# A change to a kernel

A Trainium2 kernel in raw Bass. Each change is traced through the code before it is run; then its result is given, and at the end why.

## The inputs

From the reference program:

~~~python
D_MODEL = 1024
BATCH = 1
SEQ = 256
DEPTH = 1
DEC_BATCH = 8
DEC_SEQ = 4
PAST_LEN = 1024
PAGE_SIZE = 128
MIX_W = D_MODEL
POOL_W = MIX_W // 2
POOL_WINDOWS = (2, 4, 8, 16)
N_POOL_GROUPS = 4
POOL_GW = POOL_W // N_POOL_GROUPS
POOL_STATE = 15
ATT_W = MIX_W - POOL_W
HEAD_DIM = 128
N_HEADS = ATT_W // HEAD_DIM
IDX_HEADS = 8
IDX_DIM = 64
TOPK_MAX = 256
ROPE_THETA = 10000.0
Q_BLOCK = 128
N_KEYS = 128
N_EXPERTS = N_KEYS * N_KEYS
PEER_HEADS = 8
PEER_TOPK = 16
PEER_QDIM = 256
PEER_HALF = PEER_QDIM // 2
PEER_BLOCK = 128
EPS = 1e-6
SPLIT_SIZES = (POOL_W, N_HEADS * HEAD_DIM, HEAD_DIM, HEAD_DIM, IDX_HEADS * IDX_DIM, IDX_DIM, IDX_HEADS)
IN_W = POOL_W + N_HEADS * HEAD_DIM + 2 * HEAD_DIM + IDX_HEADS * IDX_DIM + IDX_DIM + IDX_HEADS
kernel_name = "hybrid_pool_dsa_peer_step"
_drawn_inputs = setup_inputs
def setup_inputs(seed: int = 0) -> dict:
    key = jax.random.key(seed)
    ks = jax.random.split(key, 24)
    f32 = jnp.float32
    n_pages = PAST_LEN // PAGE_SIZE
    n_used = DEC_BATCH * n_pages
    n_pool = (n_used * 5 + 3) // 4
    nrm = lambda k, shape, s: jax.random.normal(k, shape, f32) * s
    perm = jax.random.permutation(ks[0], n_pool)[:n_used]
    return {
        "x_prompt": nrm(ks[1], (BATCH, SEQ, D_MODEL), 1.0),
        "x_sample": nrm(ks[2], (DEC_BATCH, DEC_SEQ, D_MODEL), 1.0),
        "cache_k": nrm(ks[3], (DEPTH, n_pool, PAGE_SIZE, HEAD_DIM), 1.0),
        "cache_v": nrm(ks[4], (DEPTH, n_pool, PAGE_SIZE, HEAD_DIM), 1.0),
        "cache_ik": nrm(ks[5], (DEPTH, n_pool, PAGE_SIZE, IDX_DIM), 1.0),
        "state_pool": nrm(ks[6], (DEPTH, DEC_BATCH, POOL_STATE, POOL_W), 1.0),
        "page_table": perm.reshape(DEC_BATCH, n_pages).astype(jnp.int32),
        "norm1_g": 1.0 + nrm(ks[7], (DEPTH, D_MODEL), 0.02),
        "w_in": nrm(ks[8], (DEPTH, D_MODEL, IN_W), D_MODEL ** -0.5),
        "q_norm_g": 1.0 + nrm(ks[9], (DEPTH, HEAD_DIM), 0.02),
        "k_norm_g": 1.0 + nrm(ks[10], (DEPTH, HEAD_DIM), 0.02),
        "w_pool": nrm(ks[11], (DEPTH, N_POOL_GROUPS, POOL_GW, POOL_GW), POOL_GW ** -0.5),
        "pool_scale": 1.0 + nrm(ks[12], (DEPTH, POOL_W), 0.1),
        "w_o": nrm(ks[13], (DEPTH, MIX_W, D_MODEL), MIX_W ** -0.5),
        "norm2_g": 1.0 + nrm(ks[14], (DEPTH, D_MODEL), 0.02),
        "w_pq": nrm(ks[15], (DEPTH, D_MODEL, PEER_HEADS * PEER_QDIM), D_MODEL ** -0.5),
        "sub_keys": nrm(ks[16], (DEPTH, PEER_HEADS, 2, N_KEYS, PEER_HALF), PEER_HALF ** -0.5),
        "expert_u": nrm(ks[17], (DEPTH, N_EXPERTS, D_MODEL), D_MODEL ** -0.5),
        "expert_v": nrm(ks[18], (DEPTH, N_EXPERTS, D_MODEL), 0.35),
    }
def setup_inputs(seed=0):
    import zlib
    import numpy as np
    out = dict(_drawn_inputs(seed))
    spreads = {}
    factors = {'q_norm_g': 5.968, 'norm2_g': 2.8}
    for name, (base, spread) in spreads.items():
        noise = np.random.default_rng([zlib.crc32(name.encode()), seed]).standard_normal(out[name].shape)
        drawn = base * np.exp(spread * noise) if base else spread * noise
        out[name] = __import__('jax').numpy.asarray(drawn.astype(out[name].dtype))
    for name, factor in factors.items():
        out[name] = (out[name] * factor).astype(out[name].dtype)
    return out
~~~

## The kernel

This version passes the check below. Parts that the changes do not touch are left out, as marked.

~~~python
from contextlib import ExitStack
import numpy as np
import concourse.bass as bass
from concourse import mybir
ALU = mybir.AluOpType
ACT = mybir.ActivationFunctionType
AX = mybir.AxisListType.X
F32 = mybir.dt.float32
F32R = mybir.dt.float32r
BF16 = mybir.dt.bfloat16
I32 = mybir.dt.int32
U32 = mybir.dt.uint32
P = 128
BANK = 512
EPS = 1e-6
THETA = 10000.0
NEG = -1e30
TAKEN = -3e38
WINDOWS = (2, 4, 8, 16)
def shape_constants(SEQ, DB, DS, PAST, NH, HD, IH, ID, NST):
    NT = SEQ + DB * DS
    pos = np.concatenate([np.arange(SEQ), np.tile(PAST + np.arange(DS), DB)]).astype(np.float32)
    tabs = []
    for dim in (HD, ID):
        half = dim // 2
# ... lines 26 to 29 left out
    NW = len(WINDOWS)
    band = np.zeros((SEQ, NW, SEQ), np.float32)
    band_state = np.zeros((DB * NST, NW, DB * DS), np.float32)
    band_new = np.zeros((DB * DS, NW, DB * DS), np.float32)
# ... lines 34 to 46 left out
    causal = np.where(np.arange(SEQ)[None, :] <= np.arange(SEQ)[:, None], 0.0, NEG).astype(np.float32)
# ... lines 48 to 50 left out
    for g in range(DB // 4):
        for j in range(4):
            for h in range(IH):
# ... lines 54 to 57 left out
    iota = np.tile(np.arange(P, dtype=np.float32)[None], (P, 1))
    return dict(c_rope=rope, c_band=band, c_band_state=band_state, c_band_new=band_new, c_causal=causal,
                c_causal_new=causal_new, c_fold=fold, c_own=own, c_ident=np.eye(P, dtype=np.float32), c_iota=iota)
class Named(dict):
    def __init__(self, nc, ctx):
        self.nc, self.ctx = nc, ctx
    def __missing__(self, name):
# ... lines 65 to 71 stand in the diff
    DB, NPG = page_table.shape
    SEQ = k_prompt.shape[2]
    DS = k_sample.shape[2]
    D = x_t.shape[0] * x_t.shape[1]
    HD, PAGE = cache_kt.shape[2:]
    ID = cache_ikt.shape[2]
    NPOOL = cache_kt.shape[1]
    PAST = NPG * PAGE
    NST, PW = state_pool.shape[2:]
    NG = w_pool.shape[1]
# ... lines 82 to 88 stand in the diff
    NS = DB * DS
    NT = SEQ + NS
    TILES = ((0, P), (P, P), (SEQ, NS))
    KEYS = PAST + DS
    KSEL_P = min(256, SEQ // 4)
    KSEL_S = min(256, KEYS // 4)
    SC = float(HD) ** -0.5
    RSLOTS = 2 * RH
    O_Q, O_K = PW, PW + NH * HD
    O_V = O_K + HD
# ... lines 99 to 104 stand in the diff
    psum = ctx.enter_context(nc.psum_tensor("psum", [P, 8, BANK], F32))
    base = (nc.sbuf_base + 63) // 64 * 64
    WORDS = (nc.sbuf_usable_end // 4) - base // 4 - 8
    high = [0]
    def at(name, off, shape, dt=F32):
        n = int(np.prod(shape[1:])) * (2 if dt == BF16 else 4)
        assert off * 4 + n <= WORDS * 4, (name, off, n, WORDS)
        high[0] = max(high[0], off * 4 + n)
        return nc.alloc_sbuf_tensor_at(name, shape, dt, offset=base + off * 4)
    cur = [0]
    def take(name, shape, dt=F32):
        n = (int(np.prod(shape[1:])) * (2 if dt == BF16 else 4) + 31) // 32 * 8
        t = at(name, cur[0], shape, dt)
        cur[0] += n
        return t
    ident = take("ident", [P, P])
    iota16 = take("iota16", [P, P], BF16)
    gains = take("gains", [P, 2 * KC + NG])
# ... lines 123 to 126 left out
    small = take("small", [P, 64])
    top8 = take("top8", [P, 8])
    F0 = cur[0]
    kT = take("kT", [P, DB, PAST])
# ... lines 131 to 152 stand in the diff
    diag1 = at("diag1", cur[0], [P, IH, P])
    prob_p = take("prob_p", [P, NH, SEQ])
    sr_s = at("sr_s", cur[0], [P, 4, NK])
    probT = take("probT", [P, NPG, P])
    ys_rows = take("ys_rows", [P, 2, HD])
    wo_rows = take("wo_rows", [P, 2, P])
    assert cur[0] <= Z0
    cur[0] = Z0
    z = take("z", [P, 3, IN_W])
    keysT = take("keysT", [P, RSLOTS, NK])
    A1 = cur[0]
    iqT = at("iqT", A1, [P, IH // 2, SEQ])
    ikT_p = at("ikT_p", A1 + IH // 2 * SEQ, [P, SEQ])
    sq2 = at("sq2", A1, [P, KC, NT])
    h2 = take("h2", [P, KC, NT])
    xT = take("xT", [P, KC, NT])
    D0 = cur[0]
    dT = take("dT", [P, NG, NT])
# ... lines 171 to 178 stand in the diff
    rel_s = take("rel_s", [P, 2, KEYS])
    bias_s = at("bias_s", cur[0], [NS, KEYS], BF16)
    score_s = take("score_s", [NS, KEYS])
    work_s = take("work_s", [NS, KEYS])
    qkT = take("qkT", [P, NH + 1, NT])
    fold16 = take("fold16", [NS, 2, P], BF16)
    assert cur[0] <= F0 + NK * NT + 8 * D
    cur[0] = F0 + NK * NT + 8 * D
    q_s = take("q_s", [P, DB, 8, DS])
    iq_s = take("iq_s", [64, DB, IH, DS])
    q_ring = at("q_ring", cur[0], [P, 2, SEQ])
    fold = take("fold", [NS, 2, P])
# ... lines 191 to 198 left out
    cur[0] = F0 + NK * NT + 10 * D
# ... lines 200 to 206 left out
    cur[0] = F0 + NK * NT + 10 * D + 2 * KC * NT
# ... lines 208 to 214 left out
    cur[0] = T0
# ... lines 216 to 220 left out
    cur[0] = Z0 + 2 * RSLOTS * NK
# ... lines 222 to 225 left out
    cur[0] = D0
# ... lines 227 to 230 left out
    cur[0] = F0
# ... lines 232 to 252 left out
    S = Named(nc, ctx)
    w_slice_in = [ctx.enter_context(nc.semaphore(f"w_slice_in{i}")) for i in range(SLICES)]
    w_in_ring = [ctx.enter_context(nc.semaphore(f"w_in_ring{i}")) for i in range(RING)]
    def bc(ap, axis, n):
        a = ap.unsqueeze(axis)
        shape = list(a.shape)
        shape[axis] = n
        return a.to_broadcast(shape)
# ... lines 261 to 266 stand in the diff
    EXP_AT = 28
    SLOT_BANKS = (7, 6, 1)
    SLOTS_AT = 36
# ... lines 270 to 273 left out
    assert G_AT % RING == 0 and G_END % RING == 0 and G_END <= NU - RING
    v_rows = expert_v.rearrange("a (n p) d -> (a n) p d", p=P)
    gain_loads = [(pages[0:1, :], page_table.rearrange("b n -> (b n)").unsqueeze(0)), (gains[:, :], gain_cols)]
    early_loads = [
        (rope[0:NS, 2, :], c_rope[SEQ:NT, :]), (rope[:, 0:2, :], c_rope[0:SEQ, :].rearrange("(t p) c -> p t c", p=P)),
        (fold[:], c_fold), (causal_new[:], c_causal_new), (own[:], c_own), (iota[:], c_iota),
# ... lines 280 to 291 stand in the diff
            pg = [eng.value_load(pages[0:1, bass.ds(4 * i + (first + u), 1)], min_val=0, max_val=NPOOL - 1)
                  for u in range(4)]
            for u in range(4):
                eng.dma_start(dst[:, bass.ds((4 * i + (first + u)) * width, width)],
                              cache[0, bass.ds(pg[u], 1), :, :].rearrange("a p d -> (a p) d")).then_inc(sem, 16)
    def ik_loads(eng, first, n, sem="ik_in"):
        page_loads(eng, first, cache_ikt, ikT[:].rearrange("p b k -> p (b k)"), PAGE, S[sem], n)
    def weighed(k):
        return min(NB * (k + 1), NT)
    def rs_copy(act, copy, q4):
        act.wait_ge(S["rs_psum"], 4 * q4 + 4)
        for t in range(2):
            a = copy(sr[:, t, 4 * q4:4 * q4 + 4, :].rearrange("p a b -> p (a b)"), psum[:, 4 + t, :])
        a.then_inc(S["rs_copied"], 1)
    with nc.Block() as block:
        @block.sync
        def _(sp):
            for k in range(0, KC, 2):
# ... lines 310 to 316 stand in the diff
            sp.dma_start(pool_sample[0, :, 0:NST - DS, :], state_pool[0, :, DS:NST, :]).then_inc(S["out_done"], 16)
            Q_PQ, Q_SAMPLE = KC, KC + RSLOTS
            def load_slice(q):
                old = q - SLICES
                if old >= Q_SAMPLE:
                    sp.wait_ge(S["rq_s_psum"], (old - Q_SAMPLE) // 4 + 1)
                elif old >= Q_PQ:
                    sp.wait_ge(S["rq_psum"], old - Q_PQ + 1)
                elif old >= 4:
                    sp.wait_ge(S["wo_psum"], 2 * (old - 4) + 2)
                elif old >= 0:
                    sp.wait_ge(S["wo_half"], old + 1)
                src = w_o_half[q] if q < Q_PQ else w_pq_cols[(q - Q_PQ) % RSLOTS]
                sp.dma_start(w_slice[:, q % SLICES], src).then_inc(w_slice_in[q % SLICES], 16)
# ... lines 331 to 344 stand in the diff
            sp.wait_ge(S["rope_done"], 3)
            sp.wait_ge(S["idx_rope_done"], 3)
            for outs, col, w in ((( k_prompt, k_sample), O_K, HD), ((v_prompt, v_sample), O_V, HD),
                                 ((ik_prompt, ik_sample), O_IK, ID)):
                for t, (t0, n) in enumerate(TILES):
                    dst = outs[0][0, 0, t0:t0 + n, :] if t < 2 else outs[1][0].rearrange("b s d -> (b s) d")
                    sp.dma_start(dst, z[0:n, t, col:col + w]).then_inc(S["rows_out"], 16)
            sp.dma_start(pool_prompt[0, 0], z[P - NST:P, 1, 0:PW]).then_inc(S["rows_out"], 16)
            for b in range(DB):
                sp.dma_start(pool_sample[0, b, NST - DS:NST, :], z[b * DS:(b + 1) * DS, 2, 0:PW]
# ... lines 355 to 357 left out
            sp.wait_ge(S["log_g_done"], 2)
            for i in range(4):
                load_slice(14 + i)
                for q in (2 * i, 2 * i + 1):
                    sp.dma_start(w_o_sb[:, q].rearrange("p a k j -> p (a k) j"), w_o_half[q]).then_inc(S["w_o_in"], 16)
# ... lines 363 to 370 left out
            sp.wait_ge(S["wo_s_psum"], 1)
# ... lines 372 to 375 left out
            for n in range(FRONT):
                sp.wait_ge(S["prod_done"], n + 1)
# ... lines 378 to 382 left out
                if n == 11:
                    sp.dma_start(x1_save, xT[:]).then_inc(S["x1_saved"], 16)
            with sp.Fori(FRONT // RING + 1, NU // RING) as m:
                for s in range(RING):
                    sp.wait_ge(S["prod_done"], RING * m + (s - RING + 1))
                    load_u(RING * m + s, s)
            with sp.Fori(0, NU // RING) as m:
                for s in range(RING):
                    sp.wait_ge(S["prod_done"], RING * m + (NU + s - RING + 1))
                    load_v(RING * m + s, s)
            sp.dma_start(x_res[:], x1_save).then_inc(S["x_res_in"], 16)
            for c in range(0, KC, 2):
                sp.wait_ge(S["y_added"], c + 2)
                sp.dma_start(y_t[:, c:c + 2, :], x_res[:, c:c + 2, :]).then_inc(S["out_done"], 16)
            sp.wait_ge(S["out_done"], 16 * (1 + KC // 2))
        @block.tensor
        def _(pe):
            def tr(out, in_):
                n = in_.shape[0]
                return pe.transpose(out, in_, ident[0:n, 0:n])
            pe.wait_ge(S["ones_set"], 1)
            for c in range(KC):
                pe.wait_ge(S["sq_ready"], c + 1)
                mm = pe.matmul(psum[:, 4, 0:NT], ones[:, :], sq[:, c, :], start=(c == 0), stop=(c == KC - 1))
# ... lines 407 to 427 stand in the diff
                for i in range(2):
                    mm = z_unit(i, k)
                    if k == KC - 1:
                        mm.then_inc(S["zp_done"], 1)
            def scores_s(g, q, keys, new, banks):
                for lo, w, bank in ((0, BANK, banks[0]), (BANK, BANK, banks[1]), (PAST, DS, banks[2])):
                    for j in range(4):
                        k = new(4 * g + j) if lo == PAST else keys(4 * g + j)[:, lo:lo + w]
                        mm = pe.matmul(psum[32 * j:32 * j + 32, bank, 0:w],
                                       q[:, 4 * g + j].rearrange("p h s -> p (h s)"), k, start=True, stop=True,
                                       skip_group_check=True, tile_position=(0, 32 * j))
# ... lines 439 to 449 left out
            tr(psum[:, 3, c0 + NH * n:c0 + (NH + 1) * n], z[0:n, 2, O_K:O_K + HD]).then_inc(S["heads_s_psum"], 1)
# ... lines 451 to 459 left out
            for g in range(2):
                if g:
                    pe.wait_ge(S["idx_s_relu"], 1)
                scores_s(g, iq_s, lambda b: ikT[:, b, :], lambda b: ik_new[:, b * DS:(b + 1) * DS],
                         (0, 1, 2)).then_inc(S["idx_g_done"], 1)
# ... lines 465 to 473 left out
            def prompt_heads(t):
                n = P
                pe.wait_ge(S["rope_done"], t + 2)
                pe.wait_ge(S["idx_rope_done"], t + 2)
                for h in range(NH):
                    tr(psum[:, 0, h * n:(h + 1) * n], z[:, t, O_Q + h * HD:O_Q + (h + 1) * HD])
                tr(psum[:, 1, 0:n], z[:, t, O_K:O_K + HD])
                for h in range(IH // 2):
                    tr(psum[:, 2, h * n:(h + 1) * n], z[:, t, O_IQ + 2 * h * ID:O_IQ + 2 * (h + 1) * ID])
                tr(psum[0:ID, 3, 0:n], z[:, t, O_IK:O_IK + ID])
                mm = tr(psum[:, 3, n:2 * n], z[:, t, O_IK - ID:O_IK + ID])
                mm.then_inc(S["heads_psum"], 1)
# ... lines 486 to 501 stand in the diff
                mm.then_inc(S["idx_psum"], 1)
# ... lines 503 to 530 stand in the diff
                K = SPAN[t]
                for h in range(NH):
                    out = psum[:, 2, h * K:(h + 1) * K] if t == 0 else psum[:, h // 2, (h % 2) * K:(h % 2 + 1) * K]
                    pe.matmul(out, qkT[:, h, t * P:(t + 1) * P], qkT[:, NH, 0:K], start=True, stop=False)
                    mm = pe.matmul(out, ident[:, :], bias_p[:, t, 0:K], start=False, stop=True)
                mm.then_inc(S["log_p_psum"], 1)
            def prompt_probs(t):
# ... lines 538 to 540 left out
                for h in range(NH):
# ... lines 542 to 544 left out
            def prompt_values(t):
                pe.wait_ge(S["pT_copied"], t + 1)
                pe.wait_ge(S["p_exp"], 2)
                for h in range(NH):
                    for kt in range(t + 1):
                        mm = pe.matmul(psum[:, t, h * P:(h + 1) * P], z[:, kt, O_V:O_V + HD],
                                       probT[:, (1 - kt) * NH + h, :], start=(kt == 0), stop=(kt == t))
# ... lines 552 to 554 left out
            def wo_first(q):
                slice_in(q)
                for a in range(2):
                    c = CHUNKS[2 * q + a]
                    for k in range(4):
                        mm = pe.matmul(wo_bank(c), w_slice[:, q].rearrange("p (a k) j -> p a k j", a=2)[:, a, k, :],
                                       catT[:, k, 0:SEQ], start=(k == 0 and c % 2 == 0), stop=False,
                                       skip_group_check=True)
# ... lines 563 to 571 stand in the diff
            wo_first(2)
            prompt_values(0)
            prompt_probs(1)
            wo_first(3)
            prompt_values(1)
            pe.wait_ge(S["yb_copied"], 2)
            for i, c in enumerate(CHUNKS):
# ... lines 579 to 582 left out
                for k in range(4):
                    mm = pe.matmul(wo_bank(c), w_slice[:, i // 2].rearrange("p (a k) j -> p a k j", a=2)[:, i % 2, k, :],
                                   catT[:, 4 + k, 0:SEQ], start=False, stop=(k == 3), skip_group_check=True)
                mm.then_inc(S["wo_psum"], 1)
            for i, c in enumerate(CHUNKS):
                pe.wait_ge(S["sq2_ready"], i + 1)
# ... lines 589 to 595 stand in the diff
                slice_in(KC + r)
                if r == 1:
                    pe.wait_ge(S["log_s_copied"], 1)
                if r >= 2:
# ... lines 600 to 625 left out
            def sample_probs(g):
# ... lines 627 to 631 left out
                tr(psum[0:NS, 6 + g, P:2 * P], pnew[:, g, :]).then_inc(S["sT_psum"], 1)
            def sample_values(g):
                pe.wait_ge(S["v_in"], 16 * DB * NPG)
                pe.wait_ge(S["sT_copied"], g + 1)
                for n in range(-1, NPG):
                    for j in range(4):
                        rows = slice(32 * j, 32 * j + 32)
# ... lines 639 to 695 left out
            def rq_s(i):
# ... lines 697 to 700 left out
                for k in range(KC):
                    for j in range(4):
                        mm = pe.matmul(psum[32 * j:32 * j + 32, 6, 0:P], h2[:, k, SEQ:NT], w_slice[:, j, k, :],
                                       start=(k == 0), stop=(k == KC - 1), tile_position=(0, 32 * j),
                                       skip_group_check=True)
# ... lines 706 to 711 left out
            def rs_s(i):
                pe.wait_ge(S["q_tr_copied"], i + 1)
                for j in range(4):
                    mm = pe.matmul(psum[32 * i:32 * i + 32, 0, j * NK:(j + 1) * NK],
                                   q_tr[:, i % 2, 32 * j:32 * j + 32], keysT[:, 4 * i + j, :], start=True, stop=True,
                                   skip_group_check=True, tile_position=(0, 32 * i))
# ... lines 718 to 800 left out
        def _(act):
            def copy(out, in_):
                return act.activation(out, in_, ACT.Copy)
# ... lines 804 to 810 left out
            def head_root(i, n):
                act.wait_ge(S["head_var"], i + 1)
                act.activation(small[0:n, 16:16 + NH + 1], small[0:n, 8:8 + NH + 1], ACT.Sqrt
                               ).then_inc(S["head_root"], 1)
# ... lines 815 to 822 stand in the diff
                act.activation(rel_s[:, g, PAST:KEYS], psum[:, 2, 0:DS], ACT.Relu).then_inc(S["idx_s_relu"], 1)
            def copy_heads(t):
                act.wait_ge(S["heads_psum"], t + 1)
                cols = slice(t * P, (t + 1) * P)
                copy(iqT[:, :, cols], psum[:, 2, :].rearrange("p (h t) -> p h t", h=IH // 2))
                copy(ikT_p[0:ID, cols], psum[0:ID, 3, 0:P])
                copy(ikT_p[ID:P, cols], psum[ID:P, 3, P:2 * P])
                copy(qkT[:, NH, cols], psum[:, 1, 0:P])
                copy(qkT[:, 0:NH, cols], psum[:, 0, :].rearrange("p (h t) -> p h t", h=NH)).then_inc(S["heads_copied"], 1)
            copy_z(0)
            copy_z(1)
            head_root(0, NS)
# ... lines 835 to 845 left out
            copy(w_fold[:].rearrange("p a b -> p (a b)"), psum[:, 2, 0:2 * NS]).then_inc(S["w_fold_copied"], 1)
            head_root(1, P)
            copy_z(3)
            relu_s(0)
            copy_z(4)
            relu_s(1)
            act.wait_ge(S["score_s_psum"], 1)
            copy(score_s[:, 0:PAST], psum[0:NS, 0:2, :].rearrange("p a b -> p (a b)"))
            copy(score_s[:, PAST:KEYS], psum[0:NS, 2, 0:DS]).then_inc(S["score_s_copied"], 1)
            copy_z(5)
# ... lines 856 to 873 stand in the diff
                copy(dT[:, g, :], psum[:, 4 + (g + 1) % 4, 0:NT]).then_inc(S["pool_d_copied"], 1)
            for g in range(NG):
                act.wait_ge(S["pool_y_psum"], g + 1)
                act.activation(catT[:, g, :], psum[:, 4 + (g + 1) % 4, 0:NT], ACT.Copy,
                               scale=gains[:, 2 * KC + g:2 * KC + g + 1]).then_inc(S["pool_y_copied"], 1)
            def prompt_exp(t):
# ... lines 880 to 882 left out
                K = SPAN[t]
                for h in range(NH):
                    src = psum[:, 2, h * K:(h + 1) * K] if t == 0 else psum[:, h // 2, (h % 2) * K:(h % 2 + 1) * K]
# ... lines 886 to 911 left out
            def copy_log(g):
# ... lines 913 to 915 left out
                copy(log_s[:, g, PAST:KEYS], psum[:, few, 0:DS]).then_inc(S["log_s_copied"], 1)
            def split_w(s, q, n, free=True):
# ... lines 918 to 920 left out
                copy(w_hi[:, s], w_raw[:, s]).then_inc(S["w_hi_ready"], 1)
            def copy_q(r):
# ... lines 923 to 925 left out
                copy(q_ring[:, r % 2, :], psum[:, r % 2, 0:SEQ]).then_inc(S["rq_copied"], 1)
# ... lines 927 to 930 left out
            def copy_sT(g):
# ... lines 932 to 934 left out
                copy(pnewT[:, g, :], psum[0:NS, 6 + g, P:2 * P]).then_inc(S["sT_copied"], 1)
# ... lines 936 to 940 left out
            copy(h_hi[:, :, 0:SEQ], h2[:, :, 0:SEQ]).then_inc(S["h_hi_p"], 1)
# ... lines 942 to 958 left out
            for g in range(2):
                act.wait_ge(S["ys_psum"], g + 1)
                copy(ys_rows[:, g, :], psum[:, 6 + g, 0:HD]).then_inc(S["ys_rows_copied"], 1)
# ... lines 962 to 969 left out
            copy(wo_rows[:].rearrange("p a b -> p (a b)"), psum[:, 6, 0:2 * P]).then_inc(S["wo_rows_copied"], 1)
# ... lines 971 to 977 left out
            copy(h_hi[:, :, SEQ:NT], h2[:, :, SEQ:NT]).then_inc(S["h_hi_s"], 1)
# ... lines 979 to 998 left out
            for n in range(FRONT):
                ahead(n // RING, n % RING, n > 0)
                if n < 12 and n % 3 == 1:
# ... lines 1002 to 1005 left out
                    copy(q_rows[:, i % 2, :], psum[:, 6, 0:P]).then_inc(S["rq_s_copied"], 1)
                if n < 12 and n % 3 == 2:
# ... lines 1008 to 1011 left out
                    copy(q_tr[:, i % 2, :], psum[:, 7, 0:P]).then_inc(S["q_tr_copied"], 1)
                if n == 13:
                    act.wait_ge(S["rs_s_psum"], 4)
                    copy(sr_s[:].rearrange("p a b -> p (a b)"), psum[:, 0, :]).then_inc(S["sr_s_copied"], 1)
# ... lines 1016 to 1071 left out
        def _(pool):
# ... lines 1073 to 1078 left out
            for dst, src in gain_loads:
                pool.dma_start(dst, src).then_inc(S["gains_in"], 16)
            for dst, src in early_loads:
                pool.dma_start(dst, src).then_inc(S["consts_in"], 16)
# ... lines 1083 to 1085 left out
            for i, t in enumerate(ORDER):
# ... lines 1087 to 1089 left out
                else:
                    pool.wait_ge(S["zp_copied"], 3 * t + 2)
# ... lines 1092 to 1102 left out
                pool.tensor_tensor(x[:, :, 1], tmp[2], tmp[3], ALU.add)
                pool.tensor_scalar(iw[0:n, t, :], z[0:n, t, O_IW:IN_W], float(IH) ** -0.5, None, ALU.mult
                                   ).then_inc(S["idx_rope_done"], 1)
                if i == 0:
                    pool.wait_ge(S["idx_rope_done"], 1)
                    for g in range(2):
                        pool.tensor_tensor(fold_iw[:, g, :].rearrange("t (j h s) -> t j h s", j=4, s=DS),
# ... lines 1110 to 1124 stand in the diff
            v_loads(0, V_FIRST)
            pool.wait_ge(S["log_p_psum"], 2)
            v_loads(V_FIRST, DB * NPG - V_FIRST)
            pool.wait_ge(S["h_hi_p"], 1)
# ... lines 1129 to 1145 left out
        def _(dve):
# ... lines 1147 to 1151 left out
            def inverse_mean(out, in_, n, half):
                settle(dve.tensor_scalar(out, in_, 1.0 / n, EPS, ALU.mult, ALU.add))
                dve.reciprocal(out, out).then_inc(half, 1)
# ... lines 1155 to 1163 left out
            def rope_qk(i):
# ... lines 1165 to 1167 left out
                if t < 2:
                    dve.wait_ge(S["zp_copied"], 3 * (t + 1))
# ... lines 1170 to 1186 left out
                dve.tensor_tensor(x[:, :, 1], tmp[2], tmp[3], ALU.add).then_inc(S["rope_done"], 1)
# ... lines 1188 to 1194 left out
            for j in range(4):
                ins = dve.tensor_copy(z[0:NS, 2, ZQ * j:ZQ * (j + 1)], psum[32 * j:32 * j + 32, 0, 0:ZQ])
# ... lines 1197 to 1199 left out
            def max_p(t):
                dve.wait_ge(S["log_p_psum"], t + 1)
                rows = (psum[:, 2, :].rearrange("p (h k) -> p h k", h=NH) if t == 0 else
                        psum[:, 0:2, :].rearrange("p a (h k) -> p (a h) k", h=2))
                settle(dve.tensor_reduce(small[:, 24 + 24 * t:28 + 24 * t], rows, AX, ALU.max))
                dve.tensor_scalar(small[:, 28 + 24 * t:32 + 24 * t], small[:, 24 + 24 * t:28 + 24 * t], -SC, None, ALU.mult).then_inc(S["p_max"], 1)
            def select_p(t):
                K = SPAN[t]
# ... lines 1208 to 1214 stand in the diff
                    take_top(score, work, range(3))
                    max_p(0)
                    take_top(score, work, range(3, KSEL_P // 8))
                else:
                    take_top(score, work, range(KSEL_P // 8))
                settle(dve.tensor_tensor(work, work, score, ALU.is_equal))
                dve.scalar_tensor_tensor(bias_p[:, t, 0:K], work, NEG, causal[:, t, 0:K], ALU.mult, ALU.add
                                         ).then_inc(S["bias_p_ready"], 1)
            def norm_p(t):
                dve.wait_ge(S["p_exp"], t + 1)
                settle(dve.reciprocal(small[:, 36 + 24 * t:40 + 24 * t], small[:, 32 + 24 * t:36 + 24 * t]))
                K = SPAN[t]
                dve.tensor_tensor(prob_p[:, :, 0:K], prob_p[:, :, 0:K], bc(small[:, 36 + 24 * t:40 + 24 * t], 2, K), ALU.mult
                                  ).then_inc(S["p_norm"], 1)
            def add_wo(i):
                c = CHUNKS[i]
                dve.wait_ge(S["wo_psum"], i + 1)
                dve.tensor_tensor(xT[:, c, 0:SEQ], xT[:, c, 0:SEQ], psum[:, 4 + c // 2, (c % 2) * SEQ:(c % 2 + 1) * SEQ],
                                  ALU.add).then_inc(S["x1_prompt"], 1)
            dve.tensor_copy(fold16[:], fold[:])
            dve.wait_ge(S["score_s_copied"], 1)
            settle(dve.tensor_tensor(score_s[:, PAST:KEYS], score_s[:, PAST:KEYS], causal_new[:, :], ALU.add))
            def norm2_p(_):
                dve.wait_ge(S["ssq2_done"], 1)
                inverse_mean(rstd_b[:, 0:SEQ], psum[:, 0, 0:SEQ], D, S["rstd2_half"])
            def h2_p(_):
                dve.wait_ge(S["rstd2_root"], 1)
                for c in range(KC):
# ... lines 1243 to 1251 stand in the diff
                take_top(score_s[:, :], work_s[:, :], [r])
            settle(dve.tensor_tensor(work_s[:, :], work_s[:, :], score_s[:, :], ALU.is_equal))
            dve.tensor_scalar(bias_s[:, 0:PAST], work_s[:, 0:PAST], NEG, None, ALU.mult)
            dve.scalar_tensor_tensor(bias_s[:, PAST:KEYS], work_s[:, PAST:KEYS], NEG, causal_new[:, :], ALU.mult,
                                     ALU.add).then_inc(S["bias_s_ready"], 1)
            for g in range(2):
                dve.wait_ge(S["spread_psum"], g + 1)
                dve.tensor_tensor(log_s[:, g, 0:PAST], log_s[:, g, 0:PAST],
                                  psum[:, 2:4, :].rearrange("p a b -> p (a b)"), ALU.add)
                settle(dve.tensor_tensor(log_s[:, g, PAST:KEYS], log_s[:, g, PAST:KEYS], psum[:, 6 + g, 0:DS],
                                         ALU.add))
# ... lines 1263 to 1411 left out
            dve.wait_ge(S["x_res_in"], 16)
            for c in range(KC):
                dve.wait_ge(S["y_psum"], c + 1)
# ... lines 1415 to 1421 stand in the diff
    nc = bacc.Bacc("TRN2", target_bir_lowering=False, num_devices=1)
    a = {n: np.ascontiguousarray(inputs[n]) for n in _INS}
    SEQ, D = inputs["x_prompt"].shape[1:]
    DB, DS, _ = inputs["x_sample"].shape
    _, _, PAGE, HD = inputs["cache_k"].shape
# ... lines 1427 to 1433 stand in the diff
        return np.ascontiguousarray(w.reshape(KC, P, -1, P).transpose(2, 1, 0, 3))
    def per_part(g):
        return g.reshape(-1, P).T
    x = np.concatenate([inputs["x_prompt"].reshape(SEQ, D), inputs["x_sample"].reshape(DB * DS, D)])
    a["x_t"] = np.ascontiguousarray(x.reshape(SEQ + DB * DS, KC, P).transpose(2, 1, 0))
    a["cache_kt"] = np.ascontiguousarray(inputs["cache_k"].transpose(0, 1, 3, 2))
    a["cache_ikt"] = np.ascontiguousarray(inputs["cache_ik"].transpose(0, 1, 3, 2))
    a["gain_cols"] = np.ascontiguousarray(np.concatenate(
        [per_part(inputs["norm1_g"]), per_part(inputs["norm2_g"]), per_part(inputs["pool_scale"])], axis=1))
    heads = np.concatenate([np.tile(inputs["q_norm_g"], (NH, 1)), inputs["k_norm_g"]])
    a["head_gains"] = np.ascontiguousarray(np.tile(heads[None], (P, 1, 1)))
# ... lines 1445 to 1450 stand in the diff
    a["expert_ut"] = np.ascontiguousarray(inputs["expert_u"].reshape(-1, P, KC, P).transpose(0, 3, 2, 1))
    a.update(shape_constants(SEQ, DB, DS, PAST, (D - PW) // HD, HD, IH, ID, NST))
    outs = [("y_t", (P, D // P, SEQ + DB * DS)),
            ("k_prompt", (1, 1, SEQ, HD)), ("v_prompt", (1, 1, SEQ, HD)), ("ik_prompt", (1, 1, SEQ, ID)),
            ("pool_prompt", (1, 1, NST, PW)), ("k_sample", (1, DB, DS, HD)), ("v_sample", (1, DB, DS, HD)),
            ("ik_sample", (1, DB, DS, ID)), ("pool_sample", (1, DB, NST, PW))]
    args = {n: nc.dram_tensor(n, v.shape, mybir.dt.from_np(v.dtype), kind="ExternalInput").ap() for n, v in a.items()}
    for n, shape in outs:
        args[n] = nc.dram_tensor(n, shape, F32, kind="ExternalOutput").ap()
# ... lines 1460 to 1463 left out
~~~

## The check

Each version is built for the chip and then run in the instruction-level simulator with its race detector on. The run must end, and the outputs must be finite and agree with the reference within bounds. A version can fail by a data race, a semaphore race, a deadlock, NaN or inf, wrong values, a read of memory that it has not written, or a refusal by the build. The simulator fills memory that was never written with NaN and refuses most reads of bytes that still belong to an earlier tile. The race detector takes semaphore waits and drains, with what follows from them, as order. Queue order serves between TensorE's matmuls and transposes, except in the row-tile case below; on another engine it does not order a compute instruction's write after an earlier compute instruction's read, whatever the distance. It also counts as data races, when nothing orders them, two engines on one PSUM bank and 32-partition quadrant, reads included; two matmuls from different row tiles of one tiling mode into one bank and quadrant; and two Pool instructions in which different Q7 cores both read or both write the same 16 partitions, the cores being counted from each operand's start partition. A wait on an engine's compute instruction covers its earlier compute instructions. Most reads of SBUF or PSUM bytes last written under another tensor's name are refused, padding included.

## Change 1, to the kernel above

~~~diff
--- before.py
+++ after.py
@@ -65,7 +65,7 @@
         self[name] = self.ctx.enter_context(self.nc.semaphore(name))
         return self[name]
 def hybrid_kernel(nc, x_t, cache_kt, cache_v, cache_ikt, state_pool, page_table, gain_cols, head_gains,
-                  w_in, w_pool, w_o_half, w_pq_cols, keys_t, expert_ut, expert_v, c_rope, c_band, c_band_state, c_band_new, c_causal, c_causal_new,
+                  w_in_blocks, w_pool, w_o_half, w_pq_cols, keys_t, expert_ut, expert_v, c_rope, c_band, c_band_state, c_band_new, c_causal, c_causal_new,
                   c_fold, c_own, c_ident, c_iota,
                   y_t, k_prompt, v_prompt, ik_prompt, pool_prompt,
                   k_sample, v_sample, ik_sample, pool_sample):
@@ -82,7 +82,8 @@
     NH = (D - PW) // HD
     NK = keys_t.shape[2]
     RH = keys_t.shape[1] // 2
-    IN_W = w_in.shape[2]
+    IN_W = 4 * w_in_blocks.shape[3]
+    ZQ = IN_W // 4
     IH = (IN_W - PW - NH * HD - 2 * HD - ID) // (ID + 1)
     TK = 16
     KC = D // P
@@ -99,6 +100,7 @@
     O_IQ = O_V + HD
     O_IK = O_IQ + IH * ID
     O_IW = O_IK + ID
+    assert max(WINDOWS) <= 16 and 4 * ZQ == IN_W and O_Q <= 2 * ZQ <= O_IQ and PW <= 2 * ZQ
     assert SEQ == 2 * P and NS == 32 and D == 8 * P and PAGE == P and HD == P and NK == P and NG == 4
     assert DS == 4 and DB == 8 and IH == 8 and ID == 64 and NH == 4 and RH == 8 and NPG == 8
     ctx = ExitStack()
@@ -131,22 +133,29 @@
     ikT = at("ikT", F0, [ID, DB, PAST])
     w_o_sb = at("w_o_sb", F0, [P, 8, 2, 4, P])
     W0 = cur[0]
-    w_in_sb = take("w_in_sb", [P, KC, IN_W])
+    w_in_sb = take("w_in_sb", [P, 4, KC, ZQ])
     Z0 = cur[0]
     v_cache = at("v_cache", W0, [P, DB, NPG, HD])
     cur[0] = W0
-    band = take("band", [P, 2, NG, SEQ])
+    REACH = 144
+    band0 = take("band0", [P, NG, REACH])
+    band1 = take("band1", [P, NG, P])
+    band_state = take("band_state", [DB * NST, NG, NS])
+    band_new = take("band_new", [NS, NG, NS])
     w_pool_sb = take("w_pool_sb", [P, NG, P])
     state_sb = take("state_sb", [DB * NST, PW])
-    rel_p = take("rel_p", [P, IH, SEQ])
+    rel_p0 = take("rel_p0", [P, IH, P])
+    rel_p1 = take("rel_p1", [P, IH, SEQ])
     score_p = take("score_p", [P, SEQ])
     work_p = take("work_p", [P, SEQ])
     bias_p = take("bias_p", [P, 2, SEQ])
     causal = take("causal", [P, 2, SEQ])
     diag0 = take("diag0", [P, IH, P])
-    assert cur[0] <= W0 + DB * NPG * HD
+    assert cur[0] <= W0 + DB * NPG * HD <= W0 + 3 * KC * ZQ
     cur[0] = W0 + DB * NPG * HD
     SLICES = 4
+    EARLY = 2
+    assert cur[0] + EARLY * KC * P <= W0 + 3 * KC * ZQ
     w_slice = take("w_slice", [P, SLICES, KC, P])
     rwork = at("rwork", cur[0], [P, 2, 4, NK])
     probT_s = at("probT_s", cur[0], [P, NPG, P])
@@ -171,8 +180,6 @@
     assert cur[0] <= F0 + NK * NT
     cur[0] = F0 + NK * NT
     hT = at("hT", cur[0], [P, KC, NT])
-    band_state = at("band_state", cur[0] + NG * NT, [DB * NST, NG, NS])
-    band_new = at("band_new", cur[0] + NG * NT + NG * NS, [NS, NG, NS])
     catT = take("catT", [P, KC, NT])
     sq = at("sq", cur[0], [P, KC, NT])
     log_s = at("log_s", cur[0], [P, 2, KEYS])
@@ -261,6 +268,8 @@
     FRONT = 16
     SPAN = (P, SEQ)
     W_IK = (28, 20, 16)
+    K_SP = 48
+    K_POOL = DB * NPG - K_SP
     UNITS = ((0, 2), (0, 3), (0, 1), (1, 2), (1, 3), (1, 1), (0, 0), (1, 0))
     CHUNKS = (0, 2, 4, 6, 1, 3, 5, 7)
     V_FIRST = 3 * NPG
@@ -280,12 +289,11 @@
         (gain5[:], head_gains),
     ]
     late_loads = [
-        (band[:, 0], c_band[0:P]), (band[:, 1], c_band[P:SEQ]), (band_state[:], c_band_state),
+        (band0[:], c_band[0:P, :, 0:REACH]), (band1[:], c_band[P:SEQ, :, P:SEQ]), (band_state[:], c_band_state),
         (band_new[:], c_band_new), (w_pool_sb[:], w_pool[0].rearrange("g c n -> c g n")),
         (state_sb[:], state_pool[0].rearrange("b r d -> (b r) d")),
         (causal[:], c_causal.rearrange("(t p) c -> p t c", p=P)),
     ]
-    ZQ = IN_W // 4
     ORDER = (2, 0, 1)
     def page_loads(eng, first, cache, dst, width, sem, pages_n):
         with eng.Fori(0, pages_n // 4) as i:
@@ -310,7 +318,7 @@
                 sp.dma_start(xT[:, k:k + 2, :], x_t[:, k:k + 2, :]).then_inc(S[f"x_in{k // 2}"], 16)
             sp.dma_start(ident[:], c_ident).then_inc(S["ident_in"], 16)
             for k in range(KC):
-                sp.dma_start(w_in_sb[:, k, :], w_in[0, k * P:(k + 1) * P, :]).then_inc(S[f"w_in_in{k}"], 16)
+                sp.dma_start(w_in_sb[:, :, k, :], w_in_blocks[k]).then_inc(S[f"w_in_in{k}"], 16)
             sp.wait_ge(S["gains_in"], 16 * len(gain_loads))
             ik_loads(sp, 0, W_IK[0])
             sp.dma_start(keysT[:], keys_t).then_inc(S["keys_in"], 16)
@@ -331,14 +339,20 @@
             def k_loads(first, n):
                 page_loads(sp, first, cache_kt, kT[:].rearrange("p b k -> p (b k)"), PAGE, S["k_in"], n)
             sp.wait_ge(S["idx_g_done"], 2)
-            k_loads(0, 28)
+            k_loads(0, 8)
+            sp.wait_ge(S["zp_done"], 6)
+            for dst, src in late_loads:
+                sp.dma_start(dst, src).then_inc(S["late_in"], 16)
+            for q in range(0, EARLY):
+                load_slice(q)
+            k_loads(8, 8)
             sp.wait_ge(S["zp_done"], 8)
-            for q in range(0, 4):
+            for q in range(EARLY, 4):
                 load_slice(q)
-            k_loads(28, 20)
+            k_loads(16, 16)
             for q in range(4, 8):
                 load_slice(q)
-            k_loads(48, 16)
+            k_loads(32, K_SP - 32)
             for q in range(8, 12):
                 load_slice(q)
             sp.wait_ge(S["zp_copied"], 8)
@@ -407,21 +421,21 @@
             mm.then_inc(S["ssq_done"], 1)
             def z_unit(i, k):
                 t, j = UNITS[i]
-                w = min(BANK, IN_W - BANK * j)
-                return pe.matmul(psum[:, 4 + (i + 1) % 4, 0:w], hT[:, k, t * P:(t + 1) * P],
-                                 w_in_sb[:, k, BANK * j:BANK * j + w], start=(k == 0), stop=(k == KC - 1))
-            def z_prompt(i):
-                if i >= 4:
+                return pe.matmul(psum[:, 4 + (i + 1) % 4, 0:ZQ], hT[:, k, t * P:(t + 1) * P],
+                                 w_in_sb[:, (j + 3) % 4, k, :], start=(k == 0), stop=(k == KC - 1))
+            def z_prompt(i, first=0, last=KC):
+                if i >= 4 and first == 0:
                     pe.wait_ge(S["zp_copied"], i - 3)
-                for k in range(KC):
+                for k in range(first, last):
                     mm = z_unit(i, k)
-                mm.then_inc(S["zp_done"], 1)
+                if last == KC:
+                    mm.then_inc(S["zp_done"], 1)
             for k in range(KC):
                 pe.wait_ge(S["hT_ready"], k + 1)
                 pe.wait_ge(S[f"w_in_in{k}"], 16)
                 for j in range(4):
                     mm = pe.matmul(psum[32 * j:32 * j + 32, 0, 0:ZQ], hT[:, k, SEQ:NT],
-                                   w_in_sb[:, k, ZQ * j:ZQ * (j + 1)], start=(k == 0), stop=(k == KC - 1),
+                                   w_in_sb[:, (j + 3) % 4, k, :], start=(k == 0), stop=(k == KC - 1),
                                    tile_position=(0, 32 * j), skip_group_check=True)
                 if k == KC - 1:
                     mm.then_inc(S["z_s_done"], 1)
@@ -486,16 +500,14 @@
             pe.wait_ge(S["score_s_copied"], 1)
             prompt_heads(0)
             z_prompt(6)
-            z_prompt(7)
-            pe.wait_ge(S["heads_copied"], 1)
-            prompt_heads(1)
-            pe.wait_ge(S["zp_copied"], 8)
-            pe.wait_ge(S["heads_copied"], 2)
-            for t in range(2):
+            def prompt_idx(t):
+                pe.wait_ge(S["heads_copied"], t + 1)
+                if t == 0:
+                    pe.wait_ge(S["zp_copied"], 6)
                 for h in range(IH // 2):
                     for half in range(2):
                         rows = slice(ID * half, ID * (half + 1))
-                        out = (psum[:, 4 + half, h * P:(h + 1) * P] if t == 0 else
+                        out = (psum[:, 5 + half, h * P:(h + 1) * P] if t == 0 else
                                psum[:, 2 * half + h // 2, (h % 2) * SEQ:(h % 2 + 1) * SEQ])
                         mm = pe.matmul(out, iqT[rows, h, t * P:(t + 1) * P], ikT_p[rows, 0:SPAN[t]], start=True,
                                        stop=True, tile_position=(ID * half, 0), skip_group_check=True)
@@ -503,28 +515,34 @@
             def prompt_sums(t):
                 pe.wait_ge(S["idx_relu"], t + 1)
                 pe.wait_ge(S["diag_ready"], t + 1)
+                if t == 0:
+                    pe.wait_ge(S["zp_copied"], 7)
                 for h in range(IH):
-                    mm = pe.matmul(psum[:, 4 - 4 * t, 0:SPAN[t]], (diag0, diag1)[t][:, h, :],
-                                   rel_p[:, 4 * (h % 2) + h // 2, 0:SPAN[t]], start=(h == 0), stop=(h == IH - 1))
+                    mm = pe.matmul(psum[:, 7 - 7 * t, 0:SPAN[t]], (diag0, diag1)[t][:, h, :],
+                                   (rel_p0, rel_p1)[t][:, 4 * (h % 2) + h // 2, :], start=(h == 0), stop=(h == IH - 1))
                 mm.then_inc(S["idx_summed"], 1)
+            prompt_idx(0)
+            prompt_heads(1)
+            z_prompt(7, 0, KC // 2)
             prompt_sums(0)
+            z_prompt(7, KC // 2)
+            prompt_idx(1)
             pe.wait_ge(S["late_in"], 16 * len(late_loads))
+            pe.wait_ge(S["zp_copied"], 8)
             for g in range(NG):
                 cols = slice(g * P, (g + 1) * P)
                 bank = 4 + (g + 1) % 4
-                if g == 3:
+                if g == 2:
                     pe.wait_ge(S["score_p_ready"], 1)
-                pe.matmul(psum[:, bank, 0:SEQ], z[:, 0, cols], band[:, 0, g, :], start=True, stop=False)
-                pe.matmul(psum[:, bank, 0:SEQ], z[:, 1, cols], band[:, 1, g, :], start=False, stop=True)
+                pe.matmul(psum[:, bank, 0:REACH], z[:, 0, cols], band0[:, g, :], start=True, stop=False,
+                          skip_group_check=True)
+                pe.matmul(psum[:, bank, P:SEQ], z[:, 1, cols], band1[:, g, :], start=False, stop=True,
+                          skip_group_check=True)
                 pe.matmul(psum[:, bank, SEQ:NT], state_sb[:, cols], band_state[:, g, :], start=True, stop=False)
                 mm = pe.matmul(psum[:, bank, SEQ:NT], z[0:NS, 2, cols], band_new[:, g, :], start=False, stop=True)
                 mm.then_inc(S["pool_d_psum"], 1)
                 if g == 1:
                     prompt_sums(1)
-            for g in range(NG):
-                pe.wait_ge(S["pool_d_copied"], g + 1)
-                pe.matmul(psum[:, 4 + (g + 1) % 4, 0:NT], w_pool_sb[:, g, :], dT[:, g, :], start=True, stop=True
-                          ).then_inc(S["pool_y_psum"], 1)
             def prompt_logits(t):
                 pe.wait_ge(S["idx_relu"], 2)
                 pe.wait_ge(S["bias_p_ready"], t + 1)
@@ -563,9 +581,13 @@
                 mm.then_inc(S["wo_half"], 1)
             def slice_in(q):
                 pe.wait_ge(w_slice_in[q % SLICES], 16 * (q // SLICES + 1))
+            prompt_logits(0)
+            for g in range(NG):
+                pe.wait_ge(S["pool_d_copied"], g + 1)
+                pe.matmul(psum[:, 4 + (g + 1) % 4, 0:NT], w_pool_sb[:, g, :], dT[:, g, :], start=True, stop=True
+                          ).then_inc(S["pool_y_psum"], 1)
             pe.wait_ge(S["pool_y_copied"], NG)
             wo_first(0)
-            prompt_logits(0)
             wo_first(1)
             prompt_logits(1)
             prompt_probs(0)
@@ -589,7 +611,8 @@
                 mm = pe.matmul(psum[:, 0, 0:SEQ], ones[:, :], sq2[:, c, 0:SEQ], start=(i == 0), stop=(i == KC - 1))
             mm.then_inc(S["ssq2_done"], 1)
             def sample_logits(g):
-                pe.wait_ge(S["k_in"], 16 * DB * NPG)
+                pe.wait_ge(S["k_in"], 16 * K_SP)
+                pe.wait_ge(S["k_in_pool"], 16 * K_POOL)
                 scores_s(g, q_s, lambda b: kT[:, b, :], lambda b: qkT[:, NH, SEQ + b * DS:SEQ + (b + 1) * DS],
                          ((2, 3, 1), (6, 7, 5))[g]).then_inc(S["log_g_done"], 1)
             def rq(r):
@@ -815,8 +838,7 @@
             def copy_z(i):
                 t, j = UNITS[i]
                 act.wait_ge(S["zp_done"], i + 1)
-                w = min(BANK, IN_W - BANK * j)
-                copy(z[:, t, BANK * j:BANK * j + w], psum[:, 4 + (i + 1) % 4, 0:w]).then_inc(S["zp_copied"], 1)
+                copy(z[:, t, ZQ * j:ZQ * (j + 1)], psum[:, 4 + (i + 1) % 4, 0:ZQ]).then_inc(S["zp_copied"], 1)
             def relu_s(g):
                 act.wait_ge(S["idx_g_done"], g + 1)
                 act.activation(rel_s[:, g, 0:PAST], psum[:, 0:2, :].rearrange("p a b -> p (a b)"), ACT.Relu)
@@ -856,18 +878,14 @@
             copy_heads(0)
             head_root(2, P)
             copy_z(6)
-            copy_z(7)
-            copy_heads(1)
             def idx_relu(t):
                 act.wait_ge(S["idx_psum"], t + 1)
-                if t:
-                    act.wait_ge(S["idx_summed"], 1)
-                    out, rows = rel_p[:].rearrange("p h k -> p (h k)"), psum[:, 0:4, :].rearrange("p a b -> p (a b)")
-                else:
-                    out = rel_p[:, :, 0:P]
-                    rows = psum[:, 4:6, :].rearrange("p a (h k) -> p (a h) k", k=P)
+                out = (rel_p0, rel_p1)[t][:].rearrange("p h k -> p (h k)")
+                rows = (psum[:, 5:7, :], psum[:, 0:4, :])[t].rearrange("p a b -> p (a b)")
                 act.activation(out, rows, ACT.Relu).then_inc(S["idx_relu"], 1)
             idx_relu(0)
+            copy_heads(1)
+            copy_z(7)
             idx_relu(1)
             for g in range(NG):
                 act.wait_ge(S["pool_d_psum"], g + 1)
@@ -1110,15 +1128,19 @@
                                            fold[:, g, :].rearrange("t (j h s) -> t j h s", j=4, s=DS),
                                            iw[0:NS, 2, :].unsqueeze(1).unsqueeze(3).to_broadcast([NS, 4, IH, DS]),
                                            ALU.mult).then_inc(S["fold_iw_ready"], 1)
-            pool.wait_ge(S["zp_done"], 8)
+            def k_loads(first, n):
+                page_loads(pool, first, cache_kt, kT[:].rearrange("p b k -> p (b k)"), PAGE, S["k_in_pool"], n)
+            pool.wait_ge(S["zp_done"], 6)
             pool.wait_ge(S["idx_rope_done"], 3)
             pool.wait_ge(S["ident_in"], 16)
             pool.tensor_tensor(diag0[:], bc(ident[:], 1, IH), bc(iw[:, 0, :], 2, P), ALU.mult
                                ).then_inc(S["diag_ready"], 1)
-            for dst, src in late_loads:
-                pool.dma_start(dst, src).then_inc(S["late_in"], 16)
+            pool.wait_ge(S["idx_g_done"], 2)
+            k_loads(K_SP, 8)
+            pool.wait_ge(S["zp_done"], 8)
             pool.tensor_tensor(diag1[:], bc(ident[:], 1, IH), bc(iw[:, 1, :], 2, P), ALU.mult
                                ).then_inc(S["diag_ready"], 1)
+            k_loads(K_SP + 8, K_POOL - 8)
             def v_loads(first, n):
                 page_loads(pool, first, cache_v, v_cache[:].rearrange("p b n d -> p (b n d)"), HD, S["v_in"], n)
             pool.wait_ge(S["pool_y_psum"], NG)
@@ -1208,7 +1230,7 @@
                 score, work = score_p[:, 0:K], work_p[:, 0:K]
                 dve.wait_ge(S["idx_summed"], t + 1)
                 dve.wait_ge(S["late_in"], 16 * len(late_loads))
-                dve.tensor_tensor(score, psum[:, 4 - 4 * t, 0:K], causal[:, t, 0:K], ALU.add
+                dve.tensor_tensor(score, psum[:, 7 - 7 * t, 0:K], causal[:, t, 0:K], ALU.add
                                   ).then_inc(S["score_p_ready"], 1)
                 dve.wait_ge(S["score_p_ready"], t + 1)
                 if t:
@@ -1243,9 +1265,9 @@
                     dve.scalar_tensor_tensor(h2[:, c, 0:SEQ], xT[:, c, 0:SEQ], gains[:, KC + c:KC + c + 1],
                                              rstd_a[:, 0:SEQ], ALU.mult, ALU.mult).then_inc(S["h2_ready"], 1)
             between = {3: ((rope_qk, 2),),
-                       9: ((select_p, 0), (select_p, 1), (norm_p, 0)),
-                       10: ((max_p, 1),), 11: ((norm_p, 1),), 19: ((norm2_p, 0), (h2_p, 0))}
-            between.update({15 + i: ((add_wo, 2 * i), (add_wo, 2 * i + 1)) for i in range(KC // 2)})
+                       5: ((select_p, 0),), 7: ((select_p, 1), (norm_p, 0)),
+                       8: ((max_p, 1),), 9: ((norm_p, 1),), 17: ((norm2_p, 0), (h2_p, 0))}
+            between.update({13 + i: ((add_wo, 2 * i), (add_wo, 2 * i + 1)) for i in range(KC // 2)})
             for r in range(KSEL_S // 8):
                 for step, which in between.get(r, ()):
                     step(which)
@@ -1415,7 +1437,7 @@
                 dve.tensor_tensor(x_res[:, c, :], x_res[:, c, :], psum[:, (c + 6) % 8, 0:NT], ALU.add
                                   ).then_inc(S["y_added"], 1)
     ctx.close()
-_INS = ["cache_v", "state_pool", "page_table", "w_in", "w_pool", "expert_v"]
+_INS = ["cache_v", "state_pool", "page_table", "w_pool", "expert_v"]
 def kernel(**inputs):
     import concourse.bacc as bacc
     from concourse.bass_utils import run_bass_kernel_spmd
@@ -1427,7 +1449,7 @@
     ID = inputs["cache_ik"].shape[3]
     NST, PW = a["state_pool"].shape[2:]
     NH = (D - PW) // HD
-    IH = (a["w_in"].shape[2] - PW - NH * HD - 2 * HD - ID) // (ID + 1)
+    IH = (inputs["w_in"].shape[2] - PW - NH * HD - 2 * HD - ID) // (ID + 1)
     PAST = a["page_table"].shape[1] * PAGE
     KC = D // P
     def cols(w):
@@ -1445,6 +1467,8 @@
     pairs = np.stack([cols(inputs["w_o"][0])[list(pair)] for pair in ((0, 2), (4, 6), (1, 3), (5, 7))])
     a["w_o_half"] = np.ascontiguousarray(np.concatenate(
         [pairs[:, :, :, 4 * h:4 * h + 4].transpose(0, 2, 1, 3, 4) for h in range(2)]).reshape(8, P, KC, P))
+    w_in = inputs["w_in"][0]
+    a["w_in_blocks"] = np.ascontiguousarray(np.roll(w_in.reshape(KC, P, 4, -1), -1, axis=2))
     a["w_pq_cols"] = cols(inputs["w_pq"][0])
     keys = inputs["sub_keys"][0]
     a["keys_t"] = np.ascontiguousarray(keys.reshape(-1, keys.shape[2], HD).transpose(2, 0, 1))
~~~

### Trace

1. Hunks in order.
- The `w_in` argument becomes `w_in_blocks`; `IN_W` and `ZQ` derive from it, with one new assert.
- `w_in_sb` becomes [P, 4, KC, ZQ]. `band` splits into `band0`/`band1`, `rel_p` into `rel_p0`/`rel_p1`; `band_state` and `band_new` move to W0; `EARLY` asserts appear.
- `K_SP`=48 and `K_POOL`=16 appear; `late_loads` gets new operands.
- SP: `w_in` loads, `late_loads` and two slices at `zp_done` 6, k pages in new portions.
- PE: `z_unit`, `z_prompt` in parts, sample z, `prompt_idx`, `prompt_sums` into bank 7 then 0, the band matmuls, `prompt_logits(0)` before the `pool_y` matmuls, `sample_logits` waiting on two semaphores.
- ACT: `copy_z`, `idx_relu`, order.
- Pool: `diag0`, k loads, `diag1`.
- DVE: bank 7 - 7t, the `between` table.
- Host: `_INS`, `IH`, `w_in_blocks`.

2. Weight layout. IN_W = 512+512+256+512+64+8 = 1864, ZQ = 466. `np.roll(..., -1, axis=2)` puts block j at position (j+3)%4: block 1 at 0, block 0 at 3. `w_in_sb[:, (j+3) % 4, k, :]` matches for sample and prompt. The load `w_in_sb[:, :, k, :]` from [128, 4, 466] matches in shape. Assert: 512 <= 932 <= 1280 holds.

3. Do z readers still wait for the right unit? Blocks end at columns 466, 932, 1398 and 1864. The Pool rope reads 1280..1864 (blocks 2 and 3) and waits `zp_copied` 3t+2: for t=0 units (0,2),(0,3); for t=1 five units, through (1,3). `rope_qk` reads 512..1152 (blocks 1 and 2) at 3(t+1), which adds (0,1), then (1,1). In-place rope columns do not meet later copies of block 0 (0..466). The band matmuls read 0..512 after `zp_copied` 8. Closed.

4. W0 layout in words: band0 0-576, band1 -1088, band_state -1216, band_new -1344, w_pool -1856, state -2368, rel_p0 -3392, rel_p1 -5440, score -5696, work -5952, bias -6464, causal -6976, diag0 -8000. 8000 <= 8192 <= 11184, and 8192+2048 = 10240 <= 11184. The total W0..Z0 is 14912, as before.

5. Does anything overwrite weights still in use? Units 0 to 5 use blocks 1 to 3, positions 0 to 2, words 0..11184; units 6 and 7 use position 3. SP waits `zp_done` 6 before `late_loads` and slices 0 and 1 (8192..10240). Slices 2 and 3 (10240..12288) wait `zp_done` 8. `diag0` waits 6; `diag1`, placed past `w_slice`, waits 8. `rel_p0` follows `idx_psum` 1, which PE gives after unit 5. The sample z pass precedes all of them on PE. No overlap remains.

6. PSUM banks. Units 0..7 use banks 5,6,7,4,5,6,7,4. `prompt_idx(0)` writes banks 5 and 6 after `zp_copied` 6; its two row tiles go to different banks. `prompt_heads(1)` writes 0..3 after `heads_copied` 1, waited inside `prompt_idx(0)`. `z_prompt(7, 0, 4)` opens bank 4 after `zp_copied` 4; `prompt_sums(0)` uses bank 7 after `zp_copied` 7, so the open group in bank 4 is untouched. `prompt_idx(1)` writes 0..3 after `heads_copied` 2: half 0 in banks 0-1, half 1 in 2-3.

7. Band loop banks: g=0 bank 5 and g=1 bank 6, whose ACT readers finished at `idx_relu` 1, waited in `prompt_sums(0)`. `prompt_sums(1)` uses bank 0 after `idx_relu` 2. g=2 takes bank 7 after `score_p_ready` 1, DVE's read of it. g=3 takes bank 4 after `zp_copied` 8. `prompt_logits(0)` writes bank 2 after `idx_relu` 2; `prompt_logits(1)` writes banks 0 and 1 after `bias_p_ready` 2, behind DVE's read of bank 0.

8. Do the truncated bands leave wrong or unwritten columns? A source row s <= 127 with window 16 reaches 142, below 144; rows from 128 reach only columns from 128. The first matmul has `start=True` on 0:144 and the second adds on 128:256. The Trainium skill's PSUM page says the start clears written bits over the whole bank, so 128:144 add and 144:256 overwrite. The later start on SEQ:NT clears bits, not data.

9. Head order: `rel_p0` from banks 5 and 6 gives index 4*half+h. `rel_p1` gives (2*half+h//2)*2+h%2, the same. `prompt_sums` reads 4*(h%2)+h//2, and the widths 128 and 256 match `SPAN`.

10. Could the queues deadlock? ACT: `copy_heads(0)`, `head_root(2)`, `copy_z(6)`, `idx_relu(0)`, `copy_heads(1)`, `copy_z(7)`, `idx_relu(1)`. PE: heads 0, z6, idx 0, heads 1, half of z7, sums 0, rest of z7, idx 1. Each ACT wait except that of `head_root(2)` on `head_var`, which DVE raises, is met by PE work that needs only earlier ACT items. `prompt_heads(1)` needs `rope_done` 3, from DVE's r=3 entry, before `select_p(0)` at 5. `diag_ready` 1 needs `zp_done` 6; `diag1` needs 8, after sums 0. `late_in` needs SP only past `idx_g_done` 2 and `zp_done` 6. All advance.

11. DVE r=7: `select_p(1)` needs `idx_summed` 2, and its `max_p(0)` needs `log_p_psum` 1, which needs `bias_p_ready` 1 from r=5. `norm_p(0)` needs `p_exp` 1; ACT gets there after the `pool_y` copies, whose matmuls follow `prompt_logits(0)`. `prompt_logits(1)` needs `bias_p_ready` 2, given before `norm_p(0)`. Then `max_p(1)` at 8 and `norm_p(1)` at 9. `add_wo` sits at 13..16 and `norm2_p` at 17. No cycle.

12. Pages: SP loads 8+8+16+16 = 48, Pool 8+8 = 16 from page 48. `sample_logits` waits 768 on `k_in` and 256 on `k_in_pool`. kT overlays ikT; both issuers wait `idx_g_done` 2. Page indices are in SBUF by then, since SP waits `gains_in` before its ik loads and PE's scores depend on ik.

13. `v_loads(0, 24)` writes words 0..3072 after `pool_y_psum` 4. That covers the bands, w_pool, state and 704 words of `rel_p0`, last read by `prompt_sums(0)` earlier on PE. The rest waits `log_p_psum` 2, behind readers of rel_p1, bias_p and diag0; DVE's reads of score, work and causal precede `bias_p_ready` 2. `prob_p` over `diag1`: `prompt_sums(1)` precedes `prompt_logits(0)` on PE; the head of `prompt_exp` is left out.

14. Host: `IH` now reads `inputs["w_in"]`, `w_in` leaves `_INS`, and the new array enters `a` before `args` is formed. The call itself is left out.

15. The riskiest access is the early overwrite of `w_in_sb` at `zp_done` 6; the roll that puts block 0 in position 3 closes it. The bank 7 reuse is closed by `score_p_ready` at g=2. Nothing followed reaches a failure; the forecast is a pass, with residual doubt for the lines left out.

Verdict before the run: it passes the check (chance of passing: 84 in 100).

### Result

The version passed the check.

## Why change 1 passed

A near version failed with a data race:

~~~text
RaceCondition: Single-core race (core 0)
WRITE(band_state_91) without proper synchronization with prior op READ(hT_90) which is PE instruction #150, but this WRITE is only synchronized with PE instructions through #134. The current op is SDMA packets on HWDGE queue of SP (qSPDynamicHW) engines 0,1,2,3,4,5,6,7,8,9,10,11,12,13,14 (#53 on engine 0).
Prior Instruction I-1174 :  PE Matmult out=[dt.float32@psum_set+3584:[[4096, 128], [1, 466]]] in=[dt.float32@w_in_sb_60_set+13048:[[14912, 128], [1, 466]], dt.float32@hT_90_set+1152:[[2304, 128], [1, 128]]] start_tensor_calc=False stop_tensor_calc=False tile_size=(128, 128) tile_position=(0, 0) 
[cut]
~~~

From that version to this one:

~~~diff
--- before.py
+++ after.py
@@ -141,4 +141,6 @@
     band0 = take("band0", [P, NG, REACH])
     band1 = take("band1", [P, NG, P])
+    band_state = take("band_state", [DB * NST, NG, NS])
+    band_new = take("band_new", [NS, NG, NS])
     w_pool_sb = take("w_pool_sb", [P, NG, P])
     state_sb = take("state_sb", [DB * NST, PW])
@@ -179,6 +181,4 @@
     cur[0] = F0 + NK * NT
     hT = at("hT", cur[0], [P, KC, NT])
-    band_state = at("band_state", cur[0] + NG * NT, [DB * NST, NG, NS])
-    band_new = at("band_new", cur[0] + NG * NT + NG * NS, [NS, NG, NS])
     catT = take("catT", [P, KC, NT])
     sq = at("sq", cur[0], [P, KC, NT])
~~~

The weakest point is the early `late_loads`. SP issues them after `sp.wait_ge(S["zp_done"], 6)`, while units 6 and 7 still have to read `hT`.

In the near version `band_state` stood at `cur[0] + NG * NT`, word 1152 of `hT`, 128 words long. Unit 6 is (0, 0); at k = 4 it reads `hT[:, 4, 0:128]`, words 4·288 = 1152 to 1280: the same words. The message names this pair: the `hT` operand at +1152, the weight operand at +13048 = 11184 + 4·466 (position 3, k = 4), and output +3584 = bank 7. `band_new` took words 1280 to 1408, which unit 7 reads at k = 4; that second conflict is likely, not run.

This version has `band_state = take("band_state", ...)` and `band_new` after `band1`, at words 1088 to 1344 of W0. Those bytes belong to positions 0 to 2 of `w_in_sb` (0 to 11184). Units 6 and 7 read only position 3, because of the host's `np.roll` and `(j + 3) % 4`, so six finished units free them.

The deciding rule comes from the message: a write must be ordered after the earlier PE read. The old code waited for all eight units before its late loads.

On a chip. No chip run of this version is shown, and a pass in the simulator leaves that open.

The trace in hindsight. Steps 4 and 5 decided it: the recounted layout, with `band_state` at 1088 to 1216 and `band_new` to 1344, against units 6 and 7 in position 3. Step 5 asks only about weights; no step names `hT`, the operand that the near version raced on, so the reason for moving the two buffers was missed although their new place was closed.

Step 10 is false in "needs only earlier ACT items": the PE work also waits `rope_done` from DVE and `idx_rope_done` and `diag_ready` from Pool; the same step then partly covers this.

The band fill behind step 8, the head of `prompt_exp` in steps 11 and 13 and the host call in step 14 rested on left-out lines; the pass settles those doubts for the simulator.

To carry over. When loads are moved ahead of the last matmuls of a phase, check each load's destination against every operand those matmuls still read, the activations (`hT`) as well as the weights (`w_in_sb`).
